# A change to a kernel

A Trainium2 kernel in raw Bass. Each change is traced through the code before it is run; then its result is given, and at the end why.

## The inputs

From the reference program:

~~~python
D_MODEL = 1024
BATCH = 1
SEQ = 1024
DEPTH = 1
CHUNK = 64
HEAD_DIM = 64
A_HEADS = 8
A_KV_HEADS = 2
A_GROUP = A_HEADS // A_KV_HEADS
WINDOW = 128
WINDOW_CHUNKS = WINDOW // CHUNK
BAND = WINDOW_CHUNKS * CHUNK
B_HEADS = 4
B_V_DIM = 2 * HEAD_DIM
Q_BLOCK = 128
A_Q = A_HEADS * HEAD_DIM
A_KV = A_KV_HEADS * HEAD_DIM
B_QK = B_HEADS * 2 * HEAD_DIM
B_V = B_HEADS * B_V_DIM
D_MIX = A_Q + B_V
D_IN = A_Q + 2 * A_KV + 2 * B_QK + B_V
SPLITS = [A_Q, A_Q + A_KV, A_Q + 2 * A_KV, A_Q + 2 * A_KV + B_QK, A_Q + 2 * A_KV + 2 * B_QK]
N_BUCKETS = 32
MAX_DISTANCE = 128
D_FF = 2816
CONV_WIDTH = 3
D_PLE = 256
NEG_INF = -1e30
EPS = 1e-6
kernel_name = 'hybrid_swa_sink_diffattn_convffn_block'
_drawn_inputs = setup_inputs
def setup_inputs(seed: int = 0) -> dict:
    key = jax.random.key(seed)
    ks = jax.random.split(key, 20)
    f32 = jnp.float32
    nrm = lambda k, shp, sc: jax.random.normal(k, shp, f32) * sc
    return {
        'x': nrm(ks[0], (BATCH, SEQ, D_MODEL), 1.0),
        'p': nrm(ks[1], (DEPTH, BATCH, SEQ, D_PLE), 1.0),
        'w_in': nrm(ks[2], (DEPTH, D_MODEL, D_IN), D_MODEL ** -0.5),
        'w_out': nrm(ks[3], (DEPTH, D_MIX, D_MODEL), D_MIX ** -0.5),
        'sinks': nrm(ks[4], (DEPTH, A_HEADS), 0.5),
        'lambda_q': nrm(ks[5], (DEPTH, 2, HEAD_DIM), 0.1),
        'lambda_k': nrm(ks[6], (DEPTH, 2, HEAD_DIM), 0.1),
        'subln_gain': 1.0 + nrm(ks[7], (DEPTH, B_V_DIM), 0.02),
        'rel_bias': nrm(ks[8], (N_BUCKETS, A_HEADS + B_HEADS), 0.5),
        'norm_mix': 1.0 + nrm(ks[9], (DEPTH, D_MODEL), 0.02),
        'norm_ffn': 1.0 + nrm(ks[10], (DEPTH, D_MODEL), 0.02),
        'norm_ple': 1.0 + nrm(ks[11], (DEPTH, D_MODEL), 0.02),
        'w_ffn_in': nrm(ks[12], (DEPTH, D_MODEL, 2 * D_FF), D_MODEL ** -0.5),
        'conv_w': nrm(ks[13], (DEPTH, CONV_WIDTH, D_FF), CONV_WIDTH ** -0.5),
        'conv_b': nrm(ks[14], (DEPTH, D_FF), 0.01),
        'w_ffn_out': nrm(ks[15], (DEPTH, D_FF, D_MODEL), D_FF ** -0.5),
        'w_ple': nrm(ks[16], (DEPTH, D_PLE, D_MODEL), D_PLE ** -0.5),
        'w_ple_gate': nrm(ks[17], (DEPTH, D_MODEL, D_MODEL), D_MODEL ** -0.5),
        'norm_final': 1.0 + nrm(ks[18], (D_MODEL,), 0.02),
    }
def setup_inputs(seed=0):
    import zlib
    import numpy as np
    out = dict(_drawn_inputs(seed))
    spreads = {}
    factors = {'sinks': 64.0,
     'subln_gain': 5.159,
     'norm_mix': 2.819,
     'norm_ffn': 4.352,
     'norm_ple': 64.0,
     'conv_b': 25.338,
     'norm_final': 8.444}
    for name, (base, spread) in spreads.items():
        noise = np.random.default_rng([zlib.crc32(name.encode()), seed]).standard_normal(out[name].shape)
        drawn = base * np.exp(spread * noise) if base else spread * noise
        out[name] = __import__('jax').numpy.asarray(drawn.astype(out[name].dtype))
    for name, factor in factors.items():
        out[name] = (out[name] * factor).astype(out[name].dtype)
    return out
~~~

## The kernel

This version passes the check below. Parts that the changes do not touch are left out, as marked.

~~~python
import math
from contextlib import ExitStack
import numpy as np
import concourse.bass as bass
from concourse import mybir
F32 = mybir.dt.float32
F32R = mybir.dt.float32r
ALU = mybir.AluOpType
ACT = mybir.ActivationFunctionType
AX = mybir.AxisListType
P = 128
D = 1024
SEQ = 1024
KD = D // P
NT = SEQ // P
CHUNK = 64
NCH = SEQ // CHUNK
HD = 64
AH, AKV, BH = 8, 2, 4
NB, MAXD = 32, 128
DFF = 2816
NF = DFF // P
# ... lines 23 to 29 left out
HALF = 512
# ... lines 31 to 33 left out
LOWEST = -3.0e38
NEG_INF = -1e30
SPLIT3 = ((0, 0), (0, 1), (1, 0))
# ... lines 37 to 47 left out
def build(nc, x, p, w_in, w_out, sinks, lambda_q, lambda_k, subln_gain, rel_bias, norm_mix, norm_ffn,
# ... lines 49 to 52 left out
    attn = ExitStack()
    late = ExitStack()
    addr = {}
    def sb(stack, name, shape, dt=F32):
        return stack.enter_context(nc.sbuf_tensor(name, shape, dt))
# ... lines 58 to 62 left out
    ident = sb(ctx, "ident", [P, P])
    cols = sb(ctx, "cols", [P, 4 * NF])
    stat = sb(ctx, "stat", [P, 64])
    ps = ctx.enter_context(nc.psum_tensor("ps", [P, 8, HALF], F32))
    psf = ps[:, :, :].rearrange("p b n -> p (b n)")
    k_a = sb(attn, "k_a", [P, 2, SEQ], F32R)
    v_a = sb(attn, "v_a", [P, 2 * NT, 2, P], F32R)
    w_sl = sb(attn, "w_sl", [P, 2, 2, KD, P], F32R)
    w_raw = sb(attn, "w_raw", [P, KD, P])
    small = sb(attn, "small", [P, 64])
    sinkt = sb(attn, "sinkt", [P, 8])
    lamt = sb(attn, "lamt", [P, 8])
    farc = sb(attn, "farc", [P, BH])
    qk = sb(attn, "qk", [P, 2, 2, 2, SEQ], F32R)
    v_b = sb(attn, "v_b", [P, NT, BH, 2 * P], F32R)
# ... lines 78 to 88 left out
    e_t = sb(attn, "e_t", [P, 2, 2, SEQ])
    a_t = sb(attn, "a_t", [P, 2, SEQ], F32R)
    bias_b = sb(attn, "bias_b", [P, BH, 2 * P])
# ... lines 92 to 102 stand in the diff
                                                                           s=2, l=2, c=NCH, u=2)
    raw = sb(late, "raw", [P, 3, D])
# ... lines 105 to 108 left out
    conv = sb(late, "conv", [P, D])
    gel = sb(late, "gel", [P, D])
# ... lines 111 to 114 left out
    ut = wbuf[:, 12 * D:16 * D].rearrange("p (s l n) -> p s l n", s=2, l=2)
    wp = wbuf[:, 0:4 * D].rearrange("p (l k n) -> p l k n", l=2, k=KP)
# ... lines 117 to 123 stand in the diff
    b_scores b_max b_exp b_diff b_turned b_thi b_tlo b_pv b_part b_ms b_pow b_y b_yturned b_yhi b_ylo
# ... lines 125 to 131 stand in the diff
    def ring(name, n):
# ... lines 133 to 139 stand in the diff
        for u in range(2):
            tiles.append([(QA0 + HD * (2 * s + u), HD), (QA0 + HD * (4 + 2 * s + u), HD)])
    for hh in range(BH):
        tiles.append([(QB0 + P * hh, P)])
        tiles.append([(KB0 + P * hh, P)])
    NTILE = len(tiles)
# ... lines 146 to 154 stand in the diff
            return k_a[:, part, sl]
        st, u = (j - 1) // 2, (j - 1) % 2
# ... lines 157 to 159 left out
    def unit_src(u):
        src = ps[:, unit_bank(u), :]
# ... lines 162 to 169 left out
    mix_v = mix_dram
    def row(v, n):
        return bass.AP(v.tensor, v.offset, [[0, P], [1, n]])
    def bits(ap):
        return ap.bitcast(F32)
    block = ctx.enter_context(nc.Block())
    @block.sync
    def _(sp):
# ... lines 178 to 220 left out
        for hb in range(BH):
            sp.dma_start(bias_b[:, hb, :],
                         bass.AP(bias_rows.tensor, (AH + hb) * pitch + REL0 - P, [[NREL - 1, P], [1, 2 * P]])
                         ).then_inc(S.bias_in, 16)
        for s in range(2):
            for g in range(2):
                for hh in range(2):
                    sp.dma_start(bias_a[HD * hh:HD * hh + HD, s, g, :],
                                 bass.AP(bias_rows.tensor, (4 * g + 2 * s + hh) * pitch + REL0 - HD,
                                         [[NREL - 1, HD], [1, P]])).then_inc(S.bias_in, 16)
# ... lines 231 to 237 stand in the diff
        nw = [6]
        for n in range(NA):
# ... lines 240 to 252 stand in the diff
                nw[0] += 1
            hh, i = n // NT, n % NT
            sp.wait_ge(S.b_ylo, n + 1)
            for l in range(2):
                sp.dma_start(mix_v[4 + hh, l][:, i * P:(i + 1) * P], bits(mst[:, n % 2, l, 0:P])).then_inc(b_stored[n % 2], 16)
            if n == 25:
                sp.wait_ge(S.a_pv, NA)
                sp.wait_ge(S.unit_done, NUNIT)
                for k in range(3):
                    sp.dma_start(raw[:, k, :], w_out[k * P:(k + 1) * P, :]).then_inc(raw_loaded[k % 3], 16)
# ... lines 263 to 270 stand in the diff
        sp.wait_ge(b_stored[0], 16 * NBS)
        sp.wait_ge(b_stored[1], 16 * NBS)
        for k in range(4, 8):
            for l in range(2):
                sp.dma_start(bits(act_t[:, l, k, :]), mix_v[k, l]).then_inc(S.mix_back, 16)
        sp.dma_start(g_ffn[:, :], row(norm_ffn, D)).then_inc(S.gffn_in, 16)
# ... lines 277 to 319 left out
    def _(pool):
# ... lines 321 to 325 left out
        def power(src, dst, ready, done, n):
            pool.wait_ge(ready, n + 1)
            nc.gpsimd.tensor_tensor(dst, src, stat[:, 63:64], ALU.pow).then_inc(done, 1)
        for t in range(NT):
            power(stat[:, t:t + 1], stat[:, 8 + t:9 + t], S.ms0, S.pow0, t)
        for n in range(NBS):
            if n >= 2:
                pool.wait_ge(S.b_y, n - 1)
# ... lines 334 to 344 stand in the diff
            nc.scalar.activation(dst, src, ACT.Copy, scale=scale).then_inc(done, 1)
        def square(src, junk, acc, done):
            nc.scalar.activation(junk, src, ACT.Square, accum_out=acc).then_inc(done, 1)
        def split_v(r):
            act.wait_ge(wv_loaded[r % 2], 16 * (r // 2 + 1))
            dst = wv_b[:, 0, :, P * r:P * r + P] if r < 4 else wv_a[:, 0]
# ... lines 351 to 386 left out
        def unit_hi(u):
            j, half = u // 2, u % 2
            act.wait_ge(S.unit_done, u + 1)
            copy(tile_dst(j, half, 0), unit_src(u), S.unit_hi, Q_SCALE if is_query(j) else 1.0)
# ... lines 391 to 401 left out
        def after_unit(u):
            if u % 2 == 1 and next_w[0] < NTILE:
# ... lines 404 to 439 stand in the diff
                w = P * (i + 1)
                nw = min(w, 2 * P)
                act.wait_ge(S.b_max, n + 1)
                if n >= 2:
                    act.wait_ge(S.b_diff, n - 1)
                for m in range(2):
                    near = e_t[:, pr, m, w - nw:w]
                    ins = nc.scalar.activation(near, near, ACT.Exp, bias=small[:, 32 + 16 * pr + 4 + m:32 + 16 * pr + 5 + m],
                                               accum_out=small[:, 32 + 16 * pr + 8 + m:32 + 16 * pr + 9 + m])
                    if w > nw:
                        ins = nc.scalar.activation(e_t[:, pr, m, 0:w - nw], psf[:, HALF * (1 + 2 * m):HALF * (1 + 2 * m) + w - nw],
# ... lines 451 to 478 stand in the diff
            copy(wo[:, 0, k, :], raw[:, k % 3, :], S.wo_hi)
        for t in range(NT + 1):
# ... lines 481 to 490 left out
        def f_split_hi(f, s, first=False, last=False):
# ... lines 492 to 508 left out
        f_split_hi(0, 0, first=True)
# ... lines 510 to 524 left out
        for r in range(KD + KP):
# ... lines 526 to 528 left out
            dst = act_t[:, 0, r, :] if r < KD else wp[:, 0, r - KD, :]
# ... lines 530 to 535 left out
        def ple_hi(t):
            act.wait_ge(S.tr2, t + 1)
            if t >= 2:
                act.wait_ge(S.pp_done, t - 1)
            nc.scalar.activation(ut[:, t % 2, 0, :], ps[:, 0:2, :].rearrange("p b n -> p (b n)"), ACT.Copy)
# ... lines 541 to 557 stand in the diff
        def link(ins):
            self_n[0] += 1
            ins.then_inc(S.dve_self, 1)
            dve.wait_ge(S.dve_self, self_n[0])
        def low(dst, src, hi, done, scale=None):
            if scale is None:
                ins = nc.vector.tensor_tensor(dst, src, hi.bitcast(F32), ALU.subtract)
            else:
                ins = nc.vector.scalar_tensor_tensor(out=dst, in0=src, scalar=scale, in1=hi.bitcast(F32),
                                                     op0=ALU.mult, op1=ALU.subtract)
            if done is not None:
                ins.then_inc(done, 1)
            return ins
        def mean_eps(src, dst, width, done):
            nc.vector.tensor_scalar(dst, src, 1.0 / width, EPS, ALU.mult, ALU.add).then_inc(done, 1)
        def split_v(r):
            dve.wait_ge(S.wv_hi, r + 1)
            dst = wv_b[:, :, :, P * r:P * r + P] if r < 4 else wv_a
# ... lines 576 to 621 left out
        def unit_lo(u):
            j, half = u // 2, u % 2
            dve.wait_ge(S.unit_hi, u + 1)
            low(tile_dst(j, half, 1), unit_src(u), tile_dst(j, half, 0), S.unit_lo,
                Q_SCALE if is_query(j) else None)
# ... lines 627 to 635 left out
        def after_unit(u):
            if u % 2 == 1 and next_w[0] < NTILE:
                split_w(next_w[0])
                next_w[0] += 1
        after_unit(FIRST_UNITS - 1)
        dve.wait_ge(S.act_self, 2)
        link(nc.vector.tensor_tensor(lamt[:, 4:5], lamt[:, 3:4], lamt[:, 2:3], ALU.subtract))
        link(nc.vector.tensor_scalar(lamt[:, 5:6], lamt[:, 4:5], -LAMBDA_INIT, None, ALU.add))
# ... lines 644 to 699 stand in the diff
                nw = min(w, 2 * P)
                o = 32 + 16 * pr
                dve.wait_ge(S.b_scores, n + 1)
                if n >= 2:
                    dve.wait_ge(S.b_turned, n - 1)
                for m in range(2):
                    at = HALF * (1 + 2 * m)
                    ins = nc.vector.tensor_tensor_reduce(
                        out=e_t[:, pr, m, w - nw:w], in0=psf[:, at + w - nw:at + w], in1=bias_b[:, hb, 2 * P - nw:2 * P],
                        scale=1.0, scalar=LOWEST, op0=ALU.add, op1=ALU.max, accum_out=small[:, o + m:o + m + 1])
# ... lines 710 to 712 left out
                if w > nw:
                    link(nc.vector.scalar_tensor_tensor(out=small[:, o:o + 2], in0=small[:, o + 2:o + 4],
                                                        scalar=farc[:, hb:hb + 1], in1=small[:, o:o + 2],
                                                        op0=ALU.add, op1=ALU.max))
                    nc.vector.tensor_scalar(small[:, o + 6:o + 8], small[:, o:o + 2], -1.0, farc[:, hb:hb + 1],
# ... lines 718 to 759 stand in the diff
        dve.wait_ge(S.x_again, 16 * NT)
        dve.wait_ge(S.gffn_in, 16)
        for t in range(NT + 1):
            if t < NT:
                b = 2 * (t % 2)
                dve.wait_ge(S.oproj, t + 1)
                nc.vector.tensor_tensor(h[:, t, :], ps[:, b:b + 2, :].rearrange("p b n -> p (b n)"), h[:, t, :],
                                        ALU.add).then_inc(S.h_mid, 1)
# ... lines 768 to 779 left out
        def f_split_lo(f, s, first=False, last=False):
# ... lines 781 to 810 left out
        f_split_lo(0, 0, first=True)
# ... lines 812 to 833 left out
        def ple_norm(t):
            dve.wait_ge(S.sq2, t + 1)
            mean_eps(stat[:, 56 + t % 2:57 + t % 2], stat[:, 20 + t:21 + t], D, S.ms2)
            dve.wait_ge(S.pow2, t + 1)
            nc.vector.scalar_tensor_tensor(out=xs[:, 0, :], in0=h[:, t, :], scalar=stat[:, 28 + t:29 + t],
                                           in1=g_ple[:, :], op0=ALU.mult, op1=ALU.mult).then_inc(S.xs2_ready, 1)
        def ple_lo(t):
            dve.wait_ge(S.xhi2, t + 1)
            low(ut[:, t % 2, 1, :], ps[:, 0:2, :].rearrange("p b n -> p (b n)"), ut[:, t % 2, 0, :], None)
# ... lines 843 to 867 stand in the diff
            return nc.tensor.matmul(dst, lhs, rhs, start=start, stop=stop)
        pe.wait_ge(S.ident_ready, 1)
        pe.wait_ge(S.cols_in, 32)
        nc.tensor.transpose(ps[:, 7, 0:4 * NF], prow[0:4 * NF, :], ident[0:4 * NF, 0:4 * NF]).then_inc(S.cols_t, 1)
        pe.wait_ge(S.onehot_in, 32)
        mm(ps[0:AH + BH, 6, 0:NREL], relb[:, :], oneh[:, :], True, True).then_inc(S.brow_t, 1)
# ... lines 874 to 900 left out
        def unit(u):
            j, half = u // 2, u % 2
            pe.wait_ge(S.w_lo, j + 1)
            if u == 0:
                pe.wait_ge(S.xlo0, NT)
            if u < FIRST_UNITS:
                if u >= 2:
                    pe.wait_ge(S.unit_lo, u - 1)
            else:
                pe.wait_ge(S.unit_lo, u)
            for k in range(KD):
                for n, (a, b) in enumerate(SPLIT3):
                    ins = mm(ps[:, unit_bank(u), :], w_sl[:, j % 2, a, k, :],
                             act_t[:, b, k, HALF * half:HALF * (half + 1)],
                             k == 0 and n == 0, k == KD - 1 and n == 2)
            ins.then_inc(S.unit_done, 1)
        for u in range(FIRST_UNITS):
# ... lines 918 to 967 stand in the diff
                if n >= 1:
                    pe.wait_ge(S.b_exp, n)
                if i == 0:
                    pe.wait_ge(S.unit_lo, FIRST_UNITS + 8 + 4 * hb)
                for kc in range(0, w, HALF):
                    ke = min(w, kc + HALF)
                    for z, (a, b) in enumerate(SPLIT3):
                        for m in range(2):
                            rows = slice(HD * m, HD * m + HD)
                            at = HALF * (1 + 2 * m)
                            ins = mm(psf[:, at + kc:at + ke], qk[rows, hb % 2, 0, a, i * P:(i + 1) * P],
                                     qk[rows, hb % 2, 1, b, kc:ke], z == 0, z == 2)
# ... lines 980 to 992 stand in the diff
                for k in range(nk):
# ... lines 994 to 1007 stand in the diff
            if t < NT:
                if t >= 2:
# ... lines 1010 to 1019 left out
            if t >= 1:
                u = t - 1
                pe.wait_ge(S.xs1_ready, u + 1)
# ... lines 1023 to 1031 stand in the diff
                            ins = mm(ps[:, 2 * j + half, :], wf[:, s, a, j, k * P:(k + 1) * P],
                                     act_t[:, b, k, HALF * half:HALF * (half + 1)],
                                     k == 0 and n == 0, k == KD - 1 and n == 2)
            ins.then_inc(S.f_in, 1)
        def f_out(f, s, first=False):
            pe.wait_ge(S.f_lo, f + 2)
            pe.wait_ge(S.u_lo, f + 1)
            for g in range(2 * NT):
# ... lines 1040 to 1042 left out
                for n, (a, b) in enumerate(SPLIT3):
                    ins = mm(ps[:, 4 + g % 4, :], ut[:, s, a, t * P:(t + 1) * P],
# ... lines 1045 to 1062 stand in the diff
        def ple_turn(t):
            pe.wait_ge(S.xs2_ready, t + 1)
            pe.wait_ge(p_loaded[t % 2], 16 * (t // 2 + 1))
            if t >= 1:
                pe.wait_ge(S.xlo2, t)
            for k in range(KP):
                nc.tensor.transpose(ps[:, 2, k * P:(k + 1) * P], p_in[:, t % 2, k * P:(k + 1) * P], ident[:, :])
# ... lines 1070 to 1077 stand in the diff
            if t >= 1:
                pe.wait_ge(S.sig_done, t)
            for k in range(KD):
                for n, (a, b) in enumerate(SPLIT3):
                    for half in range(2):
                        ins = mm(ps[:, 3 + half, :], ut[:, t % 2, a, k * P:(k + 1) * P],
# ... lines 1084 to 1091 stand in the diff
                        ins = mm(ps[:, 5 + half, :], pt[:, t % 2, a, k * P:(k + 1) * P],
                                 wp[:, b, k, HALF * half:HALF * (half + 1)],
                                 k == 0 and n == 0, k == KP - 1 and n == 2)
            ins.then_inc(S.pp_done, 1)
# ... lines 1096 to 1120 left out
~~~

## The check

Each version is built for the chip and then run in the instruction-level simulator with its race detector on. The run must end, and the outputs must be finite and agree with the reference within bounds. A version can fail by a data race, a semaphore race, a deadlock, NaN or inf, wrong values, a read of memory that it has not written, or a refusal by the build. The simulator fills memory that was never written with NaN and refuses most reads of bytes that still belong to an earlier tile. The race detector takes semaphore waits and drains, with what follows from them, as order. Queue order serves between TensorE's matmuls and transposes, except in the row-tile case below; on another engine it does not order a compute instruction's write after an earlier compute instruction's read, whatever the distance. It also counts as data races, when nothing orders them, two engines on one PSUM bank and 32-partition quadrant, reads included; two matmuls from different row tiles of one tiling mode into one bank and quadrant; and two Pool instructions in which different Q7 cores both read or both write the same 16 partitions, the cores being counted from each operand's start partition. A wait on an engine's compute instruction covers its earlier compute instructions. Most reads of SBUF or PSUM bytes last written under another tensor's name are refused, padding included.

## Change 1, to the kernel above

~~~diff
--- before.py
+++ after.py
@@ -92,11 +92,11 @@
     bias_a = sb(attn, "bias_a", [P, 2, 2, P])
     g_sub = sb(attn, "g_sub", [P, P])
     o_sb = sb(attn, "o_sb", [P, P])
-    o_t = sb(attn, "o_t", [P, P])
-    y_t = sb(attn, "y_t", [P, P])
+    o_t = sb(attn, "o_t", [P, 2, P])
     mst = sb(attn, "mst", [P, 2, 2, P], F32R)
     attn.close()
-    mst_a = a_t[:, :, HALF:2 * HALF].rearrange("p l (s n) -> p s l n", s=2)
+    mst_a = a_t[:, :, HALF:2 * HALF]
+    y_t = bias_a[:, 0, 0, :]
     wv_b = qk[:, :, :, :, :].rearrange("p a b c n -> p (a b c n)").rearrange("p (l k n) -> p l k n", l=2, k=KD)
     wv_a = w_sl[:, 1]
     q_a = qk[:, :, :, :, :].rearrange("p s a b n -> p (s a b n)").rearrange("p (s l c u q) -> p s l c u q",
@@ -117,7 +117,7 @@
     pt = wbuf[:, 4 * D:5 * D].rearrange("p (s l n) -> p s l n", s=2, l=2)
     g_ple, g_fin = g_ffn, a_buf[:, 0:D]
     p_in = xs[:, 1, :].rearrange("p (s n) -> p s n", s=2)
-    names = """ident_ready cols_in cols_t onehot_in brow_t brow_ready brow_out bias_in consts_in
+    names = """a_stored ident_ready cols_in cols_t onehot_in brow_t brow_ready brow_out bias_in consts_in
     consts_ready  gain_in sq0 ms0 pow0 xs0_ready tr0 xhi0 xlo0  wv_hi wv_lo vproj vhi vlo vshift
     w_loaded w_hi w_lo unit_done unit_hi unit_lo
     a_scores a_logits a_exp a_probs a_turned a_thi a_tlo a_pv a_ohi a_olo
@@ -125,7 +125,7 @@
      wo_hi wo_lo x_again mix_back oproj h_mid sq1 ms1 pow1 xs1_ready tr1 xhi1 xlo1 gffn_in
     rin rout f_hi f_lo f_in a_copied gelu_done conv_done u_ready u_hi u_lo f_out h_add pad_zero
      wg_hi wg_lo  gple_in sq2 ms2 pow2 xs2_ready tr2 xhi2 xlo2 gate_done pp_done
-    sig_done h_new sq3 ms3 pow3 o_ready o_stored dve_self act_self pool_self""".split()
+    sig_done gated h_new sq3 ms3 pow3 o_ready o_stored dve_self act_self pool_self""".split()
     for n in names:
         sem(n)
     S = type("S", (), sems)
@@ -133,7 +133,7 @@
         return [ctx.enter_context(nc.semaphore(f"{name}{k}")) for k in range(n)]
     x_loaded, wv_loaded, p_loaded = ring("x_loaded", 2), ring("wv_loaded", 2), ring("p_loaded", 2)
     raw_loaded = ring("raw_loaded", 3)
-    a_stored, b_stored = ring("a_stored", 2), ring("b_stored", 2)
+    b_stored = ring("b_stored", 2)
     ga_i = {}
     tiles = [[(KA0, P)]]
     for s in range(2):
@@ -146,9 +146,11 @@
     NUNIT = 2 * NTILE
     FIRST_UNITS = 6
     w_count = np.cumsum([16 * len(t) for t in tiles]).tolist()
-    a_fill = {s * 16 + c: FIRST_UNITS + 4 * s + k for s in range(2) for k, c in enumerate((1, 5, 9, 13))}
-    b_fill = {8 * hh + i: FIRST_UNITS + 8 + 4 * hh + k for hh in range(BH - 1) for k, i in enumerate((1, 3, 5, 7))}
-    NA, NBS = 2 * NCH, BH * NT
+    a_fill = {8 * s + c: FIRST_UNITS + 4 * s + k for s in range(2) for k, c in enumerate((1, 3, 5, 7))}
+    b_fill = {8 * hh + i: FIRST_UNITS + 8 + 4 * hh + k for hh in range(BH - 1) for k, i in enumerate((3, 5, 6, 7))}
+    NA, NBS = 2 * NT, BH * NT
+    def first_key(n, c):
+        return HD if n % NT == 0 and c == 0 else 0
     def tile_dst(j, half, part):
         sl = slice(HALF * half, HALF * (half + 1))
         if j == 0:
@@ -231,7 +233,7 @@
         sp.dma_start(g_sub[:, :], row(subln_gain, P)).then_inc(S.bias_in, 16)
         sp.wait_ge(S.vlo, NT)
         sp.wait_ge(S.vhi, NT)
-        sp.dma_start(bits(v_a[HD:P, NT + 1:2 * NT]), bits(v_a[0:HD, 1:NT])).then_inc(S.vshift, 16)
+        sp.dma_start(bits(v_a[HD:P, NT:2 * NT]), bits(v_a[0:HD, 0:NT])).then_inc(S.vshift, 16)
         sp.dma_start(bits(v_a[0:HD, NT + 1:2 * NT]), bits(v_a[HD:P, 0:NT - 1])).then_inc(S.vshift, 16)
         for j in range(1, 6):
             load_w(j)
@@ -240,13 +242,14 @@
             if n in a_fill and a_fill[n] % 2 == 1 and nw[0] < NTILE:
                 load_w(nw[0])
                 nw[0] += 1
-            s, c = n // NCH, n % NCH
+            s, t = n // NT, n % NT
             sp.wait_ge(S.a_olo, n + 1)
             for l in range(2):
                 for g in range(2):
-                    dst = mix_v[2 * g + s, l].rearrange("(e d) t -> d e t", e=2)[:, :, c * CHUNK:(c + 1) * CHUNK]
-                    src = mst_a[0:HD, n % 2, l, P * g:P * g + P].rearrange("d (e q) -> d e q", e=2)
-                    sp.dma_start(dst, bits(src)).then_inc(a_stored[n % 2], 16)
+                    dst = mix_v[2 * g + s, l].rearrange("(e d) t -> d e t", e=2)[:, :, t * P:(t + 1) * P]
+                    for c in range(2):
+                        src = mst_a[0:HD, l, 2 * P * g + P * c:2 * P * g + P * (c + 1)].rearrange("d (e q) -> d e q", e=2)
+                        sp.dma_start(dst[:, :, c * CHUNK:(c + 1) * CHUNK], bits(src)).then_inc(S.a_stored, 16)
         for n in range(NBS):
             if n in b_fill and b_fill[n] % 2 == 1 and nw[0] < NTILE:
                 load_w(nw[0])
@@ -263,8 +266,7 @@
                 sp.wait_ge(S.w_lo, NTILE)
                 for t in range(NT):
                     sp.dma_start(h[:, t, :], x[t * P:(t + 1) * P, :]).then_inc(S.x_again, 16)
-                sp.wait_ge(a_stored[0], 32 * NA)
-                sp.wait_ge(a_stored[1], 32 * NA)
+                sp.wait_ge(S.a_stored, 128 * NA)
                 for k in range(4):
                     for l in range(2):
                         sp.dma_start(bits(act_t[:, l, k, :]), mix_v[k, l]).then_inc(S.mix_back, 16)
@@ -334,11 +336,12 @@
             power(stat[:, 16 + n % 2:17 + n % 2], stat[:, 18 + n % 2:19 + n % 2], S.b_ms, S.b_pow, n)
         for t in range(NT):
             power(stat[:, t:t + 1], stat[:, 8 + t:9 + t], S.ms1, S.pow1, t)
+        power(stat[:, 20:21], stat[:, 28:29], S.ms2, S.pow2, 0)
         for t in range(NT + 1):
-            if t < NT:
-                power(stat[:, 20 + t:21 + t], stat[:, 28 + t:29 + t], S.ms2, S.pow2, t)
+            if t + 1 < NT:
+                power(stat[:, 21 + t:22 + t], stat[:, 29 + t:30 + t], S.ms2, S.pow2, t + 1)
             if t >= 1:
-                power(stat[:, 36 + t - 1:37 + t - 1], stat[:, 44 + t - 1:45 + t - 1], S.ms3, S.pow3, t - 1)
+                power(stat[:, 35 + t:36 + t], stat[:, 43 + t:44 + t], S.ms3, S.pow3, t - 1)
     @block.scalar
     def _(act):
         def copy(dst, src, done, scale=1.0):
@@ -404,36 +407,30 @@
                 split_w(next_w[0])
                 next_w[0] += 1
         after_unit(FIRST_UNITS - 1)
-        for n in range(NA + 1):
-            pr = n % 2
+        for n in range(NA + 2):
+            o = 32 * (n % 2)
             if n < NA:
-                c = n % NCH
-                k0 = HD if c == 0 else 0
                 act.wait_ge(S.a_logits, n + 1)
-                if n >= 2:
-                    act.wait_ge(S.a_probs, n - 1)
-                for g in range(2):
-                    ex = e_t[:, pr, 0, P * g + k0:P * g + P]
-                    nc.scalar.activation(ex, ex, ACT.Exp, bias=small[:, 8 * pr + 2 + g:8 * pr + 3 + g],
-                                         accum_out=small[:, 16 + 8 * pr + g:17 + 8 * pr + g])
-                nc.scalar.activation(small[:, 16 + 8 * pr + 2:16 + 8 * pr + 4], small[:, 8 * pr + 4:8 * pr + 6],
-                                     ACT.Exp).then_inc(S.a_exp, 1)
+                for j in range(4):
+                    k0 = first_key(n, j % 2)
+                    ex = e_t[:, n % 2, 0, P * j + k0:P * (j + 1)]
+                    nc.scalar.activation(ex, ex, ACT.Exp, bias=small[:, o + 4 + j:o + 5 + j],
+                                         accum_out=small[:, o + 12 + j:o + 13 + j])
+                nc.scalar.activation(small[:, o + 16:o + 20], small[:, o + 8:o + 12], ACT.Exp).then_inc(S.a_exp, 1)
+            if n >= 2:
+                m = n - 2
+                act.wait_ge(S.a_pv, m + 1)
+                if m >= 1:
+                    act.wait_ge(S.a_stored, 128 * m)
+                copy(mst_a[0:HD, 0, :], ps[0:HD, 6 + m % 2, :], S.a_ohi)
+            if 1 <= n <= NA:
+                m = n - 1
+                act.wait_ge(S.a_turned, m + 1)
+                copy(a_t[:, 0, 0:HALF], ps[:, 5, :], S.a_thi)
             if n in a_fill:
                 unit_hi(a_fill[n])
                 after_unit(a_fill[n])
-            if n >= 1:
-                m = n - 1
-                q = m % 2
-                kk = HD if m % NCH == 0 else P
-                act.wait_ge(S.a_turned, m + 1)
-                if m >= 1:
-                    act.wait_ge(S.a_pv, m)
-                copy(a_t[0:kk, 0, 0:2 * P], ps[0:kk, 5, 0:2 * P], S.a_thi)
-                act.wait_ge(S.a_pv, m + 1)
-                if m >= 2:
-                    act.wait_ge(a_stored[q], 64 * (m // 2))
-                copy(mst_a[0:HD, q, 0, :], ps[0:HD, 6 + q, 0:2 * P], S.a_ohi)
-        for n in range(NBS + 2):
+        for n in range(NBS + 3):
             pr = n % 2
             if n < NBS:
                 i = n % NT
@@ -451,28 +448,26 @@
                                                    ACT.Exp, bias=small[:, 32 + 16 * pr + 6 + m:32 + 16 * pr + 7 + m],
                                                    accum_out=small[:, 32 + 16 * pr + 10 + m:32 + 16 * pr + 11 + m])
                 ins.then_inc(S.b_exp, 1)
-            if n >= 2:
+            if 2 <= n <= NBS + 1:
                 m = n - 2
+                act.wait_ge(S.b_pv, m + 1)
+                if m >= 1:
+                    act.wait_ge(S.b_ms, m)
+                copy(o_sb[:, :], ps[:, 7, P:2 * P], S.b_part)
+            if 1 <= n <= NBS:
+                m = n - 1
+                w = P * (m % NT + 1)
+                act.wait_ge(S.b_turned, m + 1)
+                copy(a_t[:, 0, 0:w], psf[:, 5 * HALF:5 * HALF + w], S.b_thi)
+            if n >= 3:
+                m = n - 3
                 act.wait_ge(S.b_yturned, m + 1)
                 if m >= 2:
                     act.wait_ge(b_stored[m % 2], 32 * (m // 2))
                 copy(mst[:, m % 2, 0, 0:P], ps[:, 7, 3 * P:4 * P], S.b_yhi)
-            if 1 <= n <= NBS:
-                m = n - 1
-                w = P * (m % NT + 1)
-                act.wait_ge(S.b_turned, m + 1)
-                if m >= 1:
-                    act.wait_ge(S.b_pv, m)
-                copy(a_t[:, 0, 0:w], psf[:, 5 * HALF:5 * HALF + w], S.b_thi)
             if n in b_fill:
                 unit_hi(b_fill[n])
                 after_unit(b_fill[n])
-            if 1 <= n <= NBS:
-                m = n - 1
-                act.wait_ge(S.b_pv, m + 1)
-                if m >= 1:
-                    act.wait_ge(S.b_ms, m)
-                copy(o_sb[:, :], ps[:, 7, P:2 * P], S.b_part)
         act.wait_ge(S.b_ylo, NBS)
         for k in range(KD):
             act.wait_ge(raw_loaded[k % 3], 16 * (k // 3 + 1))
@@ -541,17 +536,17 @@
             copy(pt[:, t % 2, 0, :], ps[:, 2, 0:DPLE], S.xhi2)
         ple_norm(0)
         ple_hi(0)
-        for t in range(NT):
+        for t in range(NT + 1):
+            if t >= 1:
+                act.wait_ge(S.h_new, t)
+                square(h[:, t - 1, :], conv[:, :], stat[:, 58 + t % 2:59 + t % 2], S.sq3)
             if t + 1 < NT:
                 ple_norm(t + 1)
                 ple_hi(t + 1)
-            act.wait_ge(S.gate_done, t + 1)
-            if t >= 1:
-                act.wait_ge(S.sq3, t)
-            nc.scalar.activation(conv[:, :], ps[:, 3:5, :].rearrange("p b n -> p (b n)"), ACT.Sigmoid
-                                 ).then_inc(S.sig_done, 1)
-            act.wait_ge(S.h_new, t + 1)
-            square(h[:, t, :], conv[:, :], stat[:, 58 + t % 2:59 + t % 2], S.sq3)
+            if t < NT:
+                act.wait_ge(S.gate_done, t + 1)
+                nc.scalar.activation(conv[:, :], ps[:, 3:5, :].rearrange("p b n -> p (b n)"), ACT.Sigmoid
+                                     ).then_inc(S.sig_done, 1)
     @block.vector
     def _(dve):
         self_n = [0]
@@ -644,56 +639,70 @@
         dve.wait_ge(S.bias_in, 16 * (BH + 8 + 1))
         link(nc.vector.tensor_scalar(g_sub[:, :], g_sub[:, :], 1.0 - LAMBDA_INIT, None, ALU.mult))
         link(nc.vector.memset(bias_b[0:HD, :, P + HD:2 * P], NEG_INF))
-        for n in range(NA + 1):
-            pr = n % 2
+        for n in range(NA + 2):
+            if 1 <= n <= NA:
+                m = n - 1
+                o = 32 * (m % 2)
+                dve.wait_ge(S.a_exp, m + 1)
+                link(nc.vector.tensor_tensor(small[:, o + 20:o + 24], small[:, o + 12:o + 16], small[:, o + 16:o + 20],
+                                             ALU.add))
+                link(nc.vector.reciprocal(small[:, o + 24:o + 28], small[:, o + 20:o + 24]))
+                for j in range(4):
+                    k0 = first_key(m, j % 2)
+                    ex = e_t[:, m % 2, 0, P * j + k0:P * (j + 1)]
+                    ins = nc.vector.tensor_scalar(ex, ex, small[:, o + 24 + j:o + 25 + j], None, ALU.mult)
+                ins.then_inc(S.a_probs, 1)
             if n < NA:
-                s, c = n // NCH, n % NCH
-                k0 = HD if c == 0 else 0
-                o = 8 * pr
+                s = n // NT
+                o = 32 * (n % 2)
                 dve.wait_ge(S.a_scores, n + 1)
                 if n >= 2:
                     dve.wait_ge(S.a_turned, n - 1)
-                for g in range(2):
+                for j in range(4):
+                    g, c = j // 2, j % 2
+                    k0 = first_key(n, c)
                     ins = nc.vector.tensor_tensor_reduce(
-                        out=e_t[:, pr, 0, P * g + k0:P * g + P], in0=ps[:, 1 + 2 * pr + g, 0:P - k0],
+                        out=e_t[:, n % 2, 0, P * j + k0:P * (j + 1)],
+                        in0=ps[:, 1 + 2 * (n % 2) + g, P * c + k0:P * (c + 1)],
                         in1=bias_a[:, s, g, k0:P], scale=1.0, scalar=LOWEST, op0=ALU.add, op1=ALU.max,
-                        accum_out=small[:, o + g:o + g + 1])
+                        accum_out=small[:, o + j:o + j + 1])
+                    if k0:
+                        nc.vector.memset(e_t[:, n % 2, 0, P * j:P * j + k0], 0.0)
                 link(ins)
-                link(nc.vector.scalar_tensor_tensor(out=small[:, o + 2:o + 4], in0=small[:, o:o + 2], scalar=-1.0,
-                                                    in1=sinkt[:, 4 + 2 * s:6 + 2 * s], op0=ALU.mult, op1=ALU.min))
-                nc.vector.tensor_tensor(small[:, o + 4:o + 6], small[:, o + 2:o + 4], sinkt[:, 2 * s:2 * s + 2],
-                                        ALU.add).then_inc(S.a_logits, 1)
-            if n >= 1:
+                sink = [sinkt[:, 4 * x + 2 * s:4 * x + 2 * s + 2].unsqueeze(2).to_broadcast([P, 2, 2]) for x in range(2)]
+                mx, neg, dif = (small[:, o + 4 * x:o + 4 * x + 4].rearrange("p (g c) -> p g c", g=2) for x in range(3))
+                link(nc.vector.scalar_tensor_tensor(out=neg, in0=mx, scalar=-1.0, in1=sink[1], op0=ALU.mult,
+                                                    op1=ALU.min))
+                nc.vector.tensor_tensor(dif, neg, sink[0], ALU.add).then_inc(S.a_logits, 1)
+            if n >= 2:
+                m = n - 2
+                dve.wait_ge(S.a_ohi, m + 1)
+                low(mst_a[0:HD, 1, :], ps[0:HD, 6 + m % 2, :], mst_a[0:HD, 0, :], S.a_olo)
+            if 1 <= n <= NA:
                 m = n - 1
-                q = m % 2
-                c = m % NCH
-                k0 = HD if c == 0 else 0
-                o = 16 + 8 * q
-                dve.wait_ge(S.a_exp, m + 1)
-                link(nc.vector.tensor_tensor(small[:, o + 4:o + 6], small[:, o:o + 2], small[:, o + 2:o + 4], ALU.add))
-                link(nc.vector.reciprocal(small[:, o + 6:o + 8], small[:, o + 4:o + 6]))
-                for g in range(2):
-                    ex = e_t[:, q, 0, P * g + k0:P * g + P]
-                    ins = nc.vector.tensor_scalar(ex, ex, small[:, o + 6 + g:o + 7 + g], None, ALU.mult)
-                ins.then_inc(S.a_probs, 1)
+                dve.wait_ge(S.a_thi, m + 1)
+                low(a_t[:, 1, 0:HALF], ps[:, 5, :], a_t[:, 0, 0:HALF], S.a_tlo)
             if n in a_fill:
                 unit_lo(a_fill[n])
                 after_unit(a_fill[n])
-            if n >= 1:
-                kk = HD if c == 0 else P
-                dve.wait_ge(S.a_thi, m + 1)
-                low(a_t[0:kk, 1, 0:2 * P], ps[0:kk, 5, 0:2 * P], a_t[0:kk, 0, 0:2 * P], S.a_tlo)
-                dve.wait_ge(S.a_ohi, m + 1)
-                low(mst_a[0:HD, q, 1, :], ps[0:HD, 6 + q, 0:2 * P], mst_a[0:HD, q, 0, :], S.a_olo)
-        for n in range(NBS + 2):
+        for n in range(NBS + 3):
             pr = n % 2
-            if 2 <= n:
-                m = n - 2
-                dve.wait_ge(S.b_pow, m + 1)
-                if m >= 1:
-                    dve.wait_ge(S.b_yturned, m)
-                nc.vector.scalar_tensor_tensor(out=y_t[:, :], in0=o_t[:, :], scalar=stat[:, 18 + m % 2:19 + m % 2],
-                                               in1=g_sub[:, :], op0=ALU.mult, op1=ALU.mult).then_inc(S.b_y, 1)
+            if 1 <= n <= NBS:
+                m = n - 1
+                q = m % 2
+                w = P * (m % NT + 1)
+                o = 32 + 16 * q
+                dve.wait_ge(S.b_exp, m + 1)
+                if w > 2 * P:
+                    link(nc.vector.tensor_tensor(small[:, o + 8:o + 10], small[:, o + 8:o + 10],
+                                                 small[:, o + 10:o + 12], ALU.add))
+                link(nc.vector.reciprocal(small[:, o + 12:o + 14], small[:, o + 8:o + 10]))
+                nc.vector.tensor_scalar(small[:, o + 14:o + 15], small[:, o + 13:o + 14], lamt[:, 5:6], None, ALU.mult)
+                link(nc.vector.tensor_scalar(e_t[:, q, 0, 0:w], e_t[:, q, 0, 0:w], small[:, o + 12:o + 13], None,
+                                             ALU.mult))
+                nc.vector.scalar_tensor_tensor(out=e_t[:, q, 0, 0:w], in0=e_t[:, q, 1, 0:w],
+                                               scalar=small[:, o + 14:o + 15], in1=e_t[:, q, 0, 0:w],
+                                               op0=ALU.mult, op1=ALU.add).then_inc(S.b_diff, 1)
             if n < NBS:
                 hb, i = n // NT, n % NT
                 w = P * (i + 1)
@@ -718,42 +727,35 @@
                                             ALU.mult, ALU.add)
                 nc.vector.tensor_scalar(small[:, o + 4:o + 6], small[:, o:o + 2], -1.0, None, ALU.mult
                                         ).then_inc(S.b_max, 1)
-            if 1 <= n <= NBS:
-                m = n - 1
-                q = m % 2
-                w = P * (m % NT + 1)
-                o = 32 + 16 * q
-                dve.wait_ge(S.b_exp, m + 1)
-                if w > 2 * P:
-                    link(nc.vector.tensor_tensor(small[:, o + 8:o + 10], small[:, o + 8:o + 10],
-                                                 small[:, o + 10:o + 12], ALU.add))
-                link(nc.vector.reciprocal(small[:, o + 12:o + 14], small[:, o + 8:o + 10]))
-                nc.vector.tensor_scalar(small[:, o + 14:o + 15], small[:, o + 13:o + 14], lamt[:, 5:6], None, ALU.mult)
-                link(nc.vector.tensor_scalar(e_t[:, q, 0, 0:w], e_t[:, q, 0, 0:w], small[:, o + 12:o + 13], None,
-                                             ALU.mult))
-                nc.vector.scalar_tensor_tensor(out=e_t[:, q, 0, 0:w], in0=e_t[:, q, 1, 0:w],
-                                               scalar=small[:, o + 14:o + 15], in1=e_t[:, q, 0, 0:w],
-                                               op0=ALU.mult, op1=ALU.add).then_inc(S.b_diff, 1)
-            if n >= 2:
+            if n in b_fill:
+                unit_lo(b_fill[n])
+                after_unit(b_fill[n])
+            if 2 <= n <= NBS + 1:
                 m = n - 2
-                dve.wait_ge(S.b_yhi, m + 1)
-                low(mst[:, m % 2, 1, 0:P], ps[:, 7, 3 * P:4 * P], mst[:, m % 2, 0, 0:P], S.b_ylo)
+                dve.wait_ge(S.b_part, m + 1)
+                if m >= 1:
+                    dve.wait_ge(S.b_pow, m)
+                link(nc.vector.tensor_tensor(o_t[:, m % 2, :], ps[:, 7, 0:P], o_sb[:, :], ALU.add))
+                link(nc.vector.tensor_tensor_reduce(out=o_sb[:, :], in0=o_t[:, m % 2, :], in1=o_t[:, m % 2, :],
+                                                    scale=1.0, scalar=0.0, op0=ALU.mult, op1=ALU.add,
+                                                    accum_out=small[:, 31:32]))
+                mean_eps(small[:, 31:32], stat[:, 16 + m % 2:17 + m % 2], P, S.b_ms)
             if 1 <= n <= NBS:
                 m = n - 1
                 w = P * (m % NT + 1)
                 dve.wait_ge(S.b_thi, m + 1)
                 low(a_t[:, 1, 0:w], psf[:, 5 * HALF:5 * HALF + w], a_t[:, 0, 0:w], S.b_tlo)
-            if n in b_fill:
-                unit_lo(b_fill[n])
-                after_unit(b_fill[n])
-            if 1 <= n <= NBS:
-                m = n - 1
-                dve.wait_ge(S.b_part, m + 1)
-                link(nc.vector.tensor_tensor(o_t[:, :], ps[:, 7, 0:P], o_sb[:, :], ALU.add))
-                link(nc.vector.tensor_tensor_reduce(out=o_sb[:, :], in0=o_t[:, :], in1=o_t[:, :], scale=1.0,
-                                                    scalar=0.0, op0=ALU.mult, op1=ALU.add,
-                                                    accum_out=small[:, 31:32]))
-                mean_eps(small[:, 31:32], stat[:, 16 + m % 2:17 + m % 2], P, S.b_ms)
+            if 3 <= n:
+                m = n - 3
+                dve.wait_ge(S.b_yhi, m + 1)
+                low(mst[:, m % 2, 1, 0:P], ps[:, 7, 3 * P:4 * P], mst[:, m % 2, 0, 0:P], S.b_ylo)
+            if 2 <= n <= NBS + 1:
+                m = n - 2
+                dve.wait_ge(S.b_pow, m + 1)
+                if m >= 1:
+                    dve.wait_ge(S.b_yturned, m)
+                nc.vector.scalar_tensor_tensor(out=y_t[:, :], in0=o_t[:, m % 2, :], scalar=stat[:, 18 + m % 2:19 + m % 2],
+                                               in1=g_sub[:, :], op0=ALU.mult, op1=ALU.mult).then_inc(S.b_y, 1)
         for k in range(KD):
             dve.wait_ge(S.wo_hi, k + 1)
             low(wo[:, 1, k, :], raw[:, k % 3, :], wo[:, 0, k, :], S.wo_lo)
@@ -843,25 +845,27 @@
             low(pt[:, t % 2, 1, :], ps[:, 2, 0:DPLE], pt[:, t % 2, 0, :], S.xlo2)
         ple_norm(0)
         ple_lo(0)
-        for t in range(NT):
+        for t in range(NT + 1):
+            if t >= 1:
+                m = t - 1
+                dve.wait_ge(S.sig_done, m + 1)
+                dve.wait_ge(S.pp_done, m + 1)
+                nc.vector.tensor_tensor(conv[:, :], ps[:, 5:7, :].rearrange("p b n -> p (b n)"), conv[:, :],
+                                        ALU.mult).then_inc(S.gated, 1)
+                dve.wait_ge(S.gated, m + 1)
+                nc.vector.tensor_tensor(h[:, m, :], conv[:, :], h[:, m, :], ALU.add).then_inc(S.h_new, 1)
             if t + 1 < NT:
                 ple_norm(t + 1)
+            if t >= 1:
+                dve.wait_ge(S.sq3, m + 1)
+                mean_eps(stat[:, 58 + t % 2:59 + t % 2], stat[:, 36 + m:37 + m], D, S.ms3)
+                dve.wait_ge(S.pow3, m + 1)
+                if m >= 1:
+                    dve.wait_ge(S.o_stored, 16 * m)
+                nc.vector.scalar_tensor_tensor(out=gel[:, :], in0=h[:, m, :], scalar=stat[:, 44 + m:45 + m],
+                                               in1=g_fin, op0=ALU.mult, op1=ALU.mult).then_inc(S.o_ready, 1)
+            if t + 1 < NT:
                 ple_lo(t + 1)
-            dve.wait_ge(S.sig_done, t + 1)
-            dve.wait_ge(S.pp_done, t + 1)
-            link(nc.vector.tensor_tensor(conv[:, :], ps[:, 5:7, :].rearrange("p b n -> p (b n)"), conv[:, :],
-                                         ALU.mult)) if False else None
-            nc.vector.tensor_tensor(conv[:, :], ps[:, 5:7, :].rearrange("p b n -> p (b n)"), conv[:, :],
-                                    ALU.mult).then_inc(S.u_ready, 1)
-            dve.wait_ge(S.u_ready, NF + t + 1)
-            nc.vector.tensor_tensor(h[:, t, :], conv[:, :], h[:, t, :], ALU.add).then_inc(S.h_new, 1)
-            dve.wait_ge(S.sq3, t + 1)
-            mean_eps(stat[:, 58 + t % 2:59 + t % 2], stat[:, 36 + t:37 + t], D, S.ms3)
-            dve.wait_ge(S.pow3, t + 1)
-            if t >= 1:
-                dve.wait_ge(S.o_stored, 16 * t)
-            nc.vector.scalar_tensor_tensor(out=gel[:, :], in0=h[:, t, :], scalar=stat[:, 44 + t:45 + t],
-                                           in1=g_fin, op0=ALU.mult, op1=ALU.mult).then_inc(S.o_ready, 1)
     @block.tensor
     def _(pe):
         def mm(dst, lhs, rhs, start, stop):
@@ -918,50 +922,54 @@
             unit(u)
         pe.wait_ge(S.vlo, NT)
         pe.wait_ge(S.unit_lo, FIRST_UNITS)
-        for n in range(NA + 1):
-            pr = n % 2
+        for n in range(NA + 2):
             if n < NA:
-                s, c = n // NCH, n % NCH
-                k0 = max(0, c - 1) * CHUNK
-                k1 = (c + 1) * CHUNK
+                s, t = n // NT, n % NT
                 if n >= 2:
                     pe.wait_ge(S.a_logits, n - 1)
-                if c == 0 and s == 1:
+                if t == 0 and s == 1:
                     pe.wait_ge(S.unit_lo, FIRST_UNITS + 4)
-                for m, (a, b) in enumerate(SPLIT3):
-                    for g in range(2):
-                        rows = slice(HD * g, HD * g + HD)
-                        ins = mm(ps[:, 1 + 2 * pr + g, 0:k1 - k0], q_a[rows, s, a, c, :, :].rearrange("p u q -> p (u q)"),
-                                 k_a[rows, b, k0:k1], m == 0, m == 2)
+                for c in range(2):
+                    ch = 2 * t + c
+                    k0 = first_key(n, c)
+                    for m, (a, b) in enumerate(SPLIT3):
+                        for g in range(2):
+                            rows = slice(HD * g, HD * g + HD)
+                            ins = mm(ps[:, 1 + 2 * (n % 2) + g, P * c + k0:P * (c + 1)],
+                                     q_a[rows, s, a, ch, :, :].rearrange("p u q -> p (u q)"),
+                                     k_a[rows, b, (ch - 1) * CHUNK + k0:(ch + 1) * CHUNK], m == 0, m == 2)
                 ins.then_inc(S.a_scores, 1)
-            if n in a_fill:
-                unit(a_fill[n])
-            if n >= 1:
-                m = n - 1
-                q = m % 2
-                c = m % NCH
-                k0 = HD if c == 0 else 0
-                kk = P - k0
-                pe.wait_ge(S.a_probs, m + 1)
-                if m >= 1:
-                    pe.wait_ge(S.a_tlo, m)
-                for g in range(2):
-                    ins = nc.tensor.transpose(ps[0:kk, 5, P * g:P * g + P], e_t[:, q, 0, P * g + k0:P * g + P],
-                                              ident[:, :])
-                ins.then_inc(S.a_turned, 1)
+            if n >= 2:
+                m = n - 2
                 pe.wait_ge(S.a_tlo, m + 1)
                 if m >= 2:
                     pe.wait_ge(S.a_olo, m - 1)
                 if m == 0:
                     pe.wait_ge(S.vshift, 32)
-                vt = (c - 1) // 2 if c % 2 else (NT + c // 2 if c else 0)
                 for g in range(2):
-                    for z, (a, b) in enumerate(SPLIT3):
-                        ins = mm(ps[0:HD, 6 + q, P * g:P * g + P], v_a[0:kk, vt, a, HD * g:HD * g + HD],
-                                 a_t[0:kk, b, P * g:P * g + P], z == 0, z == 2)
+                    for c in range(2):
+                        at = P * (2 * g + c)
+                        if first_key(m, c):
+                            kr, vt = slice(HD, P), NT
+                        else:
+                            kr, vt = slice(0, P), (m % NT if c else NT + m % NT)
+                        for z, (a, b) in enumerate(SPLIT3):
+                            ins = mm(ps[0:HD, 6 + m % 2, at:at + P], v_a[kr, vt, a, HD * g:HD * g + HD],
+                                     a_t[kr, b, at:at + P], z == 0, z == 2)
                 ins.then_inc(S.a_pv, 1)
+            if 1 <= n <= NA:
+                m = n - 1
+                pe.wait_ge(S.a_probs, m + 1)
+                if m >= 1:
+                    pe.wait_ge(S.a_tlo, m)
+                for j in range(4):
+                    ins = nc.tensor.transpose(ps[:, 5, P * j:P * (j + 1)], e_t[:, m % 2, 0, P * j:P * (j + 1)],
+                                              ident[:, :])
+                ins.then_inc(S.a_turned, 1)
+            if n in a_fill:
+                unit(a_fill[n])
         pe.wait_ge(S.a_olo, NA)
-        for n in range(NBS + 2):
+        for n in range(NBS + 3):
             if n < NBS:
                 hb, i = n // NT, n % NT
                 w = P * (i + 1)
@@ -980,13 +988,21 @@
                 ins.then_inc(S.b_scores, 1)
             if n in b_fill:
                 unit(b_fill[n])
-            if n >= 2:
+            if 2 <= n <= NBS + 1:
                 m = n - 2
-                pe.wait_ge(S.b_y, m + 1)
-                nc.tensor.transpose(ps[:, 7, 3 * P:4 * P], y_t[:, :], ident[:, :]).then_inc(S.b_yturned, 1)
+                hb, nk = m // NT, m % NT + 1
+                pe.wait_ge(S.b_tlo, m + 1)
+                if m >= 1:
+                    pe.wait_ge(S.b_ms, m)
+                if m >= 2:
+                    pe.wait_ge(S.b_ylo, m - 1)
+                for k in range(nk):
+                    mm(ps[:, 7, 0:2 * P], a_t[:, 0, k * P:(k + 1) * P], v_b[:, k, hb, :], k == 0, False)
+                    ins = mm(ps[:, 7, 0:P], a_t[:, 1, k * P:(k + 1) * P], v_b[:, k, hb, 0:P], False, k == nk - 1)
+                ins.then_inc(S.b_pv, 1)
             if 1 <= n <= NBS:
                 m = n - 1
-                hb, nk = m // NT, m % NT + 1
+                nk = m % NT + 1
                 pe.wait_ge(S.b_diff, m + 1)
                 if m >= 1:
                     pe.wait_ge(S.b_tlo, m)
@@ -994,14 +1010,12 @@
                     ins = nc.tensor.transpose(psf[:, 5 * HALF + k * P:5 * HALF + (k + 1) * P],
                                               e_t[:, m % 2, 0, k * P:(k + 1) * P], ident[:, :])
                 ins.then_inc(S.b_turned, 1)
-                pe.wait_ge(S.b_tlo, m + 1)
-                if m >= 1:
-                    pe.wait_ge(S.b_ylo, m)
-                    pe.wait_ge(S.b_ms, m)
-                for k in range(nk):
-                    mm(ps[:, 7, 0:2 * P], a_t[:, 0, k * P:(k + 1) * P], v_b[:, k, hb, :], k == 0, False)
-                    ins = mm(ps[:, 7, 0:P], a_t[:, 1, k * P:(k + 1) * P], v_b[:, k, hb, 0:P], False, k == nk - 1)
-                ins.then_inc(S.b_pv, 1)
+            if n >= 3:
+                m = n - 3
+                pe.wait_ge(S.b_y, m + 1)
+                pe.wait_ge(S.b_part, min(m + 2, NBS))
+                pe.wait_ge(S.b_ms, min(m + 2, NBS))
+                nc.tensor.transpose(ps[:, 7, 3 * P:4 * P], y_t[:, :], ident[:, :]).then_inc(S.b_yturned, 1)
         pe.wait_ge(S.mix_back, 16 * 16)
         pe.wait_ge(S.b_ylo, NBS)
         for t in range(NT + 1):
@@ -1023,9 +1037,11 @@
                 if u >= 2:
                     pe.wait_ge(S.xlo1, u - 1)
                 turn8(xs[:, u % 2, :], 4 + 2 * (u % 2), S.tr1)
-        def f_in(f, s):
+        def f_in(f, s, first=False):
             pe.wait_ge(S.f_lo, f + 1)
             for j in range(2):
+                if not first:
+                    pe.wait_ge((S.a_copied, S.u_ready)[j], f)
                 for half in range(2):
                     for k in range(KD):
                         for n, (a, b) in enumerate(SPLIT3):
@@ -1045,18 +1061,15 @@
                              wf[:, 1 - s, b, 2, HALF * half:HALF * (half + 1)], n == 0, n == 2)
                 ins.then_inc(S.f_out, 1)
         pe.wait_ge(S.xlo1, NT)
-        f_in(0, 0)
-        pe.wait_ge(S.u_lo, 1)
+        f_in(0, 0, first=True)
         f_in(1, 1)
         f_out(0, 0, first=True)
         with pe.Fori(0, (NF - 4) // 2) as i:
             for d in range(2):
                 f = 2 * i + (2 + d)
-                pe.wait_ge(S.u_lo, f)
                 f_in(f, d)
                 f_out(f - 1, (1 + d) % 2)
         for f in range(NF - 2, NF):
-            pe.wait_ge(S.u_lo, f)
             f_in(f, f % 2)
             f_out(f - 1, (f - 1) % 2)
         f_out(NF - 1, (NF - 1) % 2)
@@ -1070,8 +1083,6 @@
             turn8(xs[:, 0, :], 0, S.tr2)
         ple_turn(0)
         for t in range(NT):
-            if t + 1 < NT:
-                ple_turn(t + 1)
             pe.wait_ge(S.xlo2, t + 1)
             if t == 0:
                 pe.wait_ge(S.wg_lo, KD + KP)
@@ -1084,8 +1095,10 @@
                                  act_t[:, b, k, HALF * half:HALF * (half + 1)],
                                  k == 0 and n == 0, k == KD - 1 and n == 2)
             ins.then_inc(S.gate_done, 1)
+            if t + 1 < NT:
+                ple_turn(t + 1)
             if t >= 1:
-                pe.wait_ge(S.h_new, t)
+                pe.wait_ge(S.gated, t)
             for k in range(KP):
                 for n, (a, b) in enumerate(SPLIT3):
                     for half in range(2):
~~~

### Trace

1. Hunks in order.
- `o_t` gains two slots; `y_t` becomes `bias_a[:, 0, 0, :]`; `mst_a` becomes one slot, `a_t[:, :, HALF:2*HALF]`.
- Names: `a_stored` (one semaphore instead of a ring) and `gated`.
- `a_fill`, `b_fill`, `NA` = 16, `first_key`.
- SP: `vshift` ranges, eight A stores per `n`, the wait `128 * NA`.
- Pool: `pow2` runs one ahead.
- ACT, DVE and PE A loops: `NA + 2` trips, 128 queries per trip, banks 1-4 scores, 5 turned, 6-7 PV.
- ACT, DVE and PE B loops: `NBS + 3` trips, stages shifted, fills moved.
- FFN `f_in` waits split per bank pair; PLE tail reordered around `gated`.

2. Allocation. `o_t` grows by 512 bytes per partition and `y_t` loses 512, so there is no growth. `small` offsets: `o` = 0 or 32, used up to `o + 27` = 59, inside 64 columns. `y_t` keeps the name `bias_a`. Its first write is `b_y` in DVE trip 2 of B, after the last `bias_a` read in A and many `link` waits. It closes.

3. V tiles. The first DMA fills rows 64-127 of tile `NT + t` with chunk 2t; the second fills rows 0-63, from t = 1, with chunk 2t-1. For c = 0 the keys are chunks 2t-1 and 2t, which is tile `NT + t`; for c = 1 it is tile t. At t = 0, c = 0, `kr` = 64..127 of tile `NT` holds chunk 0. Rows 0-63 of tile `NT` are never read. Values agree.

4. Scores. At n = 0, c = 0 the columns are 64..128 and the keys start at `(0-1)*64+64` = 0. Each g has its own row tile and its own bank (1 and 2, or 3 and 4). The second group's start comes after the first group ends in that bank, so cleared bits harm nothing. The unwritten `e_t` columns 0-63 get `memset(..., 0.0)` before the turn, and `link(ins)` covers it. It closes.

5. A pipeline, middle trip n = 5. PE: scores 5 after `a_logits` 4; PV 3 after `a_tlo` 4 and `a_olo` 2; turn 4 after `a_probs` 5 and `a_tlo` 4. ACT: exp 5; ohi 3 after `a_pv` 4; thi 4 after `a_turned` 5. Does thi 4 overwrite `a_t` while PV 3 reads it? ACT has already passed `act.wait_ge(S.a_pv, m + 1)` with m = 3, so no. DVE's low half follows `a_thi`. Bank 5 is read by ACT, then DVE, and PE returns only after `a_tlo`. Closed.

6. `mst_a`, single slot. Each trip stores 2 x 2 x 2 = 8 DMAs, 128 counts. `act.wait_ge(S.a_stored, 128 * m)` before ohi m means every store through m-1 has landed, and store m cannot be issued before ohi m, so the full count is meaningful. At m = 15 the wait is for 1920, which covers stores 0 to 14. Store 15 has no waiter on ACT at all; the only wait for 2048 is on SP, in the late block that brings `mix_v` back.

7. Who next writes those bytes? `mst_a` is `a_t` columns 512..1023. B writes `copy(a_t[:, 0, 0:w], ...)` with w = 128*(m%8+1). At m = 4, w = 640, so columns 512..639 of part 0 are overwritten, the source of store 15's l = 0, g = 0, c = 0 DMA. This runs in ACT trip n = 5. Does any edge run from store 15's completion to ACT before that?

8. ACT waits in B up to that copy: `b_max`, `b_diff`, `b_pv`, `b_ms`, `b_turned`, `unit_done` in the fill of trip 3, and `b_yturned` plus `b_stored` inside the yhi block. In the new order, yhi handles m = n - 3 and stands after thi. `act.wait_ge(b_stored[m % 2], ...)` needs m >= 2, so its first execution is n = 5, after thi 4 in that same trip. Before the change yhi handled m = n - 2 and stood before thi, so the waits of n = 4 and n = 5 on `b_stored`, for later DMAs of the SP queue, came before thi 4. That was the only printed SP-to-ACT edge after the last A stores.

9. Other routes. `w_loaded`: fill trips give `load_w` 6, 7, 8, 9 at SP n = 3, 7, 11, 15 of A, so load 9 is issued before store 15. The next load, 10, is at B n = 5 on SP. ACT reaches its first B split at trip 5, after thi. Through others: PE waits `a_olo`, `b_exp`, `b_diff`, `b_tlo`, `b_ms`, `b_ylo`, `b_y`, `b_part`, `w_lo` and `unit_lo`; DVE waits `b_scores`, `b_exp`, `b_turned`, `b_part`, `b_pow`, `b_thi`, `b_yhi`, `b_yturned` and its fills; Pool waits on `b_y` and `b_ms`. None of these printed waits is on a DMA issued after store 15. PE's `pe.wait_ge(S.a_olo, NA)` orders PE only after DVE's low half, not after that store. The Trainium skill says the ordering an author has for a DMA is its completion semaphore. So the write of columns 512..639 is unordered with store 15's read: a data race, met at B trip 5.

10. Fills in B, a second question: can the weight loads still keep up? B fills are n = 3, 5, 6, 7 for units 14 to 17. SP issues load 10 at n = 5, behind `sp.wait_ge(S.b_ylo, 5)` of n = 4. `b_ylo` 5 is m = 4, DVE trip 7, and it now stands after the fill of unit 17. That fill calls `after_unit(17)`, which splits the next tile. The split bodies and the initial `next_w` are left out, but with loads 1..5 ahead of A and one `w_raw`, the split after unit 5 should be tile 4, which makes the one after unit 17 tile 10. DVE would then wait on tile 10 while SP waits on DVE's `b_ylo` 5. That is a likely deadlock, two trips later than step 9.

11. Rest of B. Bank 7: PV m waits `b_ms` m and `b_ylo` m-1; the turn of y waits `b_part` and `b_ms` of the next group, clamped by `min(m + 2, NBS)`. `o_sb` is rewritten only after `b_ms` m. `o_t` slot m%2 is read by y m before DVE rewrites it two groups later, with links between. These close.

12. FFN. `f_in` waits `a_copied` or `u_ready` at f for its bank pair, and `f_out` still waits `u_lo` at f + 1. The readers of `a_copied` are left out, so nothing is claimed there. PLE: gate m+1 waits `sig_done`, the second product waits `gated`, and ACT's `square` into `conv` follows `h_new`. The `pow2` and `pow3` orders on Pool match DVE's order. Nothing fails earlier there.

13. Weighing. The store race needs only printed lines: the final `a_stored` count is never waited on before ACT reuses `a_t[:, 0, 512:640]`, and moving yhi behind thi removed the edge that used to come first. It arrives at B trip 5. The load cycle arrives at trip 7 and leans on omitted split code. The forecast is a data race on the tail of `a_t`, with deadlock as the main alternative.

Verdict before the run: it fails with a data race (chance of passing: 6 in 100).

### Result

The version deadlocked.

~~~text
DeadlockException: Deadlock detected!
simulate(): machine quiescent with 35 timeline(s) still parked — deadlock:
  core 0 I-1016: parked on SemWait { wait: SyncWait { sync_type: semaphore, id: 153, ant_name: Some("b_yturned"), wait_mode: sem_ge_imm, wait_value: Some(1), wait_reg: None }, receive_overhead_ns: 8 }
  core 0 I-2305: parked on SemWait { wait: SyncWait { sync_type: semaphore, id: 129, ant_name: Some("unit_hi"), wait_mode: sem_ge_imm, wait_value: Some(15), wait_reg: None }, receive_overhead_ns: 7 }
  core 0 I-277: parked on SemWait { wait: SyncWait { sync_type: semaphore, id: 155, ant_name: Some("b_ylo"), wait_mode: sem_ge_imm, wait_value: Some(1), wait_reg: None }, receive_overhead_ns: 0 }
  core 0 I-538: parked on SemWait { wait: SyncWait { sync_type: semaphore, id: 150, ant_name: Some("b_ms"), wait_mode: sem_ge_imm, wait_value: Some(2), wait_reg: None }, receive_overhead_ns: 35 }
  core 0 I-5410: parked on SemWait { wait: SyncWait { sync_type: semaphore, id: 150, ant_name: Some("b_ms"), wait_mode: sem_ge_imm, wait_value: Some(2), wait_reg: None }, receive_overhead_ns: 29 }
[cut]
~~~

## Trying a fix

The message is cut. Its printed waits close a ring at B trip 3. DVE's `unit_lo(14)` waits `unit_hi` 15. ACT reaches `unit_hi(14)` only after yhi 0, which waits `b_yturned` 1. PE's turn of y 0 waits `b_ms` 2, also Pool's next count. DVE increments it for group 1 in trip 3, behind the fill. SP waits `b_ylo` 1. The shifted y turn with DVE's early fill set this off. A repair can put that fill behind the group's mean and `b_ylo`. The end of DVE's trip, matching ACT, also frees step 10's likely cycle: `b_ylo` 5 then precedes the split after unit 17, which moving ACT's fill would not supply. Step 9's race was only hidden, so ACT waits for all 2048 `a_stored` counts before B.

~~~diff
--- before.py
+++ after.py
@@ -431,4 +431,5 @@
                 unit_hi(a_fill[n])
                 after_unit(a_fill[n])
+        act.wait_ge(S.a_stored, 128 * NA)
         for n in range(NBS + 3):
             pr = n % 2
@@ -728,7 +729,4 @@
                 nc.vector.tensor_scalar(small[:, o + 4:o + 6], small[:, o:o + 2], -1.0, None, ALU.mult
                                         ).then_inc(S.b_max, 1)
-            if n in b_fill:
-                unit_lo(b_fill[n])
-                after_unit(b_fill[n])
             if 2 <= n <= NBS + 1:
                 m = n - 2
@@ -757,4 +755,7 @@
                 nc.vector.scalar_tensor_tensor(out=y_t[:, :], in0=o_t[:, m % 2, :], scalar=stat[:, 18 + m % 2:19 + m % 2],
                                                in1=g_sub[:, :], op0=ALU.mult, op1=ALU.mult).then_inc(S.b_y, 1)
+            if n in b_fill:
+                unit_lo(b_fill[n])
+                after_unit(b_fill[n])
         for k in range(KD):
             dve.wait_ge(S.wo_hi, k + 1)
~~~

DVE now gives `b_ms` 2 before it asks for `unit_hi` 15, and ACT and DVE both fill last. PE's next unit or head waits only for a DVE trip already behind it. All 2048 store counts come from stores issued without B's help, so the new wait adds no cycle. The risk lies later: left-out readers of the FFN banks, and `conv` in the last PLE trip, where the `sq3` wait before the sigmoid is gone. A pass is somewhat more likely than not. Chance of passing: 64 in 100.

The patched version failed with a data race.

~~~text
RaceCondition: Single-core race (core 0)
WRITE(conv) without proper synchronization with prior op WRITE(conv) which is Activation instruction #603, but this WRITE is only synchronized with Activation instructions through #602.
Prior Instruction I-1711 : ACT Activation wait:S[h_new]>=7 out=[dt.float32@conv_set:[[1024, 128], [1, 1024]], dt.float32@stat_set+59:[[64, 128], [1, 1]]] in=[dt.float32@h_set+6144:[[8192, 128], [1, 1024]], 0, 1, 0] func=ActivationFunctionType.Square  update:S[sq3]++1
Current Instruction I-1713 : ACT Activation wait:S[gate_done]>=8 out=[dt.float32@conv_set:[[1024, 128], [1, 1024]]] in=[dt.float32@ps_set+1536:[[4096, 128], [1, 1024]], 0, 1, 0] func=ActivationFunctionType.Sigmoid  update:S[sig_done]++1
~~~

### A second try, on top of the first

The first try's ring and the `a_t` store race no longer show: the run reached the last sigmoid. Another fault that they hid now shows. Instruction I-1711 is the `square` of t = 6, waiting `h_new` 7 and writing `conv` as junk; I-1713 is the sigmoid of t = 7, waiting `gate_done` 8 and writing `conv` again. ACT is synchronized only through #602, and the square is #603. The change removed `act.wait_ge(S.sq3, t)`. In earlier trips the `tr2` wait in `ple_hi(t + 1)` follows DVE's normed row and ACT's later `sq2`, likely covering the square; trip 7 calls neither helper. The repair must order square t-1 before sigmoid t. Putting that `sq3` wait back before the sigmoid does so in every trip; the shifted order stays.

~~~diff
--- before.py
+++ after.py
@@ -547,4 +547,6 @@
             if t < NT:
                 act.wait_ge(S.gate_done, t + 1)
+                if t >= 1:
+                    act.wait_ge(S.sq3, t)
                 nc.scalar.activation(conv[:, :], ps[:, 3:5, :].rearrange("p b n -> p (b n)"), ACT.Sigmoid
                                      ).then_inc(S.sig_done, 1)
~~~

In trip 7 `sq3` reaches 7 when the square of t = 6 ends, which stands earlier in the same ACT trip, so the wait closes the race and cannot deadlock. No space or count changes. The last square follows `h_new` 8, which follows the last sigmoid and DVE's reads of `conv`. What remains is the tail of trip 8 and the final values, not yet compared; a pass is likely. Chance of passing: 91 in 100.

The patched version passed the check.

The run confirms that the three mends together pass; no chip ran the patched version. The ring and the `conv` race were each reported and then gone, so both are cured. Try 2's "the `a_t` store race no longer show" misleads: no run had reported that race. Its wait and step 10's guess were not tested alone. The `a_stored` wait holds ACT's first B exponentials although `a_t[:, 0, 512:640]` is rewritten at m = 4, where it could stand; DVE's early fill is given up.

## Why change 1 failed

Each queue meets its waits in order, as the code shows, so a fill may stand ahead of a count only if no other queue needs that count before giving what the fill waits for. Before the change the turn of y waited only `b_y` of its own group, which DVE computed first in the trip. A chip would hang too; the debugging page of the Trainium skill lists an unsatisfiable set of semaphore waits as a cause.

The second rule is the check's: outside TensorE, queue order does not order two writes of the same bytes, so a semaphore wait or a drain must. `act.wait_ge(S.sq3, t)` protected `conv` before.

The trace in hindsight. Step 11 failed. It cited "the turn of y waits `b_part` and `b_ms` of the next group" and closed on buffer reuse, without setting the queues side by side. Listing trip 3 would have shown yhi before the fill on ACT and the fill before `b_ms` on DVE. Step 13 therefore weighed trips 5 and 7 while the run stopped in trip 3.

Step 9's race lies beyond that stop and no run reported it; the patched version passed with a wait in front of B. Step 8 took the old `b_stored` waits as an edge for the A stores, and nothing shown makes that false: the Trainium skill says DMA completion is not FIFO per issuing engine, yet a DMA's semaphore increment lands only after the earlier writes of its own SDMA engine, and the starting version passed with those waits.

Step 10's load cycle at trip 7 likely stands on its assumed tile order; it was never run, as the first try moved the fill behind `b_ylo` 5 at once.

Step 12 ended with "Nothing fails earlier there" and passed over the removed `act.wait_ge(S.sq3, t)`. At t = 7 no `ple_norm` stands between `square` and `Sigmoid`, both writing `conv`. The first try's run reported exactly that pair, and the patched version, with the wait back, passed.

To carry over. When a software pipeline's stages are shifted and fill work is moved on several engines, write each queue's order for the first trip that has every stage and a fill, and follow each wait to its increment, looking for a cycle across queues. For every wait that the change removes, check the last trip too, where the helpers that ordered the earlier trips no longer run.
